# A change to a kernel

A Trainium2 kernel in raw Bass. Each change is traced through the code before it is run; then its result is given, and at the end why.

## The inputs

From the reference program:

~~~python
D_MODEL = 1024
BATCH = 1
SEQ = 256
DEPTH = 2
GRID_W = 64
CTX_LEN = 256
NORM_EPS = 1e-6
A_HEADS = 4
A_DK = 128
A_DV = 128
A_CONV = 5
A_CHUNK = 64
B_HEADS = 8
B_Q_RANK = 384
B_KV_RANK = 256
B_NOPE = 64
B_ROPE = 32
B_DV = 64
B_QBLOCK = 128
ROPE_THETA = 10000.0
C_HEADS = 16
C_DH = D_MODEL // C_HEADS
WIN_R = 8
WIN_C = 16
D_FF = 2816
N_EXPERTS = 8
TOP_K = 2
D_FF_EXPERT = 3584
N_EVEN = (DEPTH + 1) // 2
N_ODD = DEPTH // 2
IN_SPLITS = (A_HEADS * A_DK, A_HEADS * A_DK, A_HEADS * A_DV, A_HEADS * A_DV, 2 * A_HEADS, 2 * A_HEADS, B_Q_RANK, B_KV_RANK, B_ROPE)
IN_DIM = sum(IN_SPLITS)
MIX_OUT = A_HEADS * A_DV + B_HEADS * B_DV
kernel_name = 'hybrid_gdn_mla_nat_moe_dit'
F32 = jnp.float32
_drawn_inputs = setup_inputs
def setup_inputs(seed: int = 0) -> dict:
    key = jax.random.key(seed)
    ks = iter(list(jax.random.split(key, 40)))
    D = D_MODEL
    nrm = lambda shape, scale: jax.random.normal(next(ks), shape, F32) * scale
    gain = lambda shape: 1.0 + 0.02 * jax.random.normal(next(ks), shape, F32)
    dt = jnp.exp(jax.random.uniform(next(ks), (N_EVEN, 2, A_HEADS), F32, math.log(1e-3), math.log(1e-1)))
    return {
        'x': nrm((BATCH, SEQ, D), 1.0),
        'c': nrm((BATCH, D), 1.0),
        'ctx': nrm((BATCH, CTX_LEN, D), 1.0),
        'c_ctx': nrm((D,), 1.0),
        'ada_w': nrm((DEPTH, D, 6 * D), 0.5 * D ** -0.5),
        'ada_b': nrm((DEPTH, 6 * D), 0.01),
        'norm_g': gain((DEPTH, 2, D)),
        'ev_w_in': nrm((N_EVEN, D, IN_DIM), D ** -0.5),
        'ev_conv_w': nrm((N_EVEN, A_CONV, 2 * A_HEADS * A_DK + A_HEADS * A_DV), A_CONV ** -0.5),
        'ev_a_log': jnp.log(jax.random.uniform(next(ks), (N_EVEN, 2, A_HEADS), F32, 1.0, 16.0)),
        'ev_dt_bias': dt + jnp.log(-jnp.expm1(-dt)),
        'ev_gdn_norm_g': gain((N_EVEN, A_DV)),
        'ev_q_norm_g': gain((N_EVEN, B_Q_RANK)),
        'ev_w_uq': nrm((N_EVEN, B_Q_RANK, B_HEADS * (B_NOPE + B_ROPE)), B_Q_RANK ** -0.5),
        'ev_kv_norm_g': gain((N_EVEN, B_KV_RANK)),
        'ev_w_ukv': nrm((N_EVEN, B_KV_RANK, B_HEADS * (B_NOPE + B_DV)), B_KV_RANK ** -0.5),
        'ev_w_out': nrm((N_EVEN, MIX_OUT, D), MIX_OUT ** -0.5),
        'ev_ffn_wg': nrm((N_EVEN, D, D_FF), D ** -0.5),
        'ev_ffn_wu': nrm((N_EVEN, D, D_FF), D ** -0.5),
        'ev_ffn_wd': nrm((N_EVEN, D_FF, D), D_FF ** -0.5),
        'od_w_qkv': nrm((N_ODD, D, 3 * D), D ** -0.5),
        'od_rpb': nrm((N_ODD, C_HEADS, 2 * WIN_R - 1, 2 * WIN_C - 1), 0.1),
        'od_w_out': nrm((N_ODD, D, D), D ** -0.5),
        'od_router': nrm((N_ODD, D, N_EXPERTS), D ** -0.5),
        'od_exp_wg': nrm((N_ODD, N_EXPERTS, D, D_FF_EXPERT), D ** -0.5),
        'od_exp_wu': nrm((N_ODD, N_EXPERTS, D, D_FF_EXPERT), D ** -0.5),
        'od_exp_wd': nrm((N_ODD, N_EXPERTS, D_FF_EXPERT, D), D_FF_EXPERT ** -0.5),
        'final_norm_g': gain((D,)),
    }
def setup_inputs(seed=0):
    import zlib
    import numpy as np
    out = dict(_drawn_inputs(seed))
    spreads = {}
    factors = {'ev_a_log': 2.788,
     'ev_gdn_norm_g': 38.884,
     'ev_q_norm_g': 8.0,
     'ev_kv_norm_g': 8.0,
     'od_rpb': 45.304,
     'final_norm_g': 10.055}
    for name, (base, spread) in spreads.items():
        noise = np.random.default_rng([zlib.crc32(name.encode()), seed]).standard_normal(out[name].shape)
        drawn = base * np.exp(spread * noise) if base else spread * noise
        out[name] = __import__('jax').numpy.asarray(drawn.astype(out[name].dtype))
    for name, factor in factors.items():
        out[name] = (out[name] * factor).astype(out[name].dtype)
    return out
~~~

## The kernel

This version passes the check below. Parts that the changes do not touch are left out, as marked.

~~~python
import math
from contextlib import ExitStack
import concourse.bass as bass
import numpy as np
from concourse import mybir
P = 128
D = 1024
KB = D // P
L = 256
NT = 2 * L // P
T = 2 * L
EPS = 1e-6
# ... lines 13 to 18 left out
GRID_W, WIN_C, WIN_R = 64, 16, 8
# ... lines 20 to 22 left out
E, FFE = 8, 3584
# ... lines 24 to 33 left out
IDENT, UP, LO, SLO, SUP, LEV5, LEV6, ROT, IOTA, SMALL = range(10)
N_CONST = 10
R_C, R_NG, R_CONV, R_QG, R_KVG = 0, 16, 48, 108, 111
WAVES = E + 3
# ... lines 38 to 46 left out
def constants():
# ... lines 48 to 71 left out
    col = GRID_W - 1 - i % GRID_W
# ... lines 73 to 76 left out
def build(nc, A, out):
    f32, i32, f32r = mybir.dt.float32, mybir.dt.int32, mybir.dt.float32r
    ALU, ACT, AX = mybir.AluOpType, mybir.ActivationFunctionType, mybir.AxisListType
    ctx = ExitStack()
    with ctx:
# ... lines 82 to 94 left out
        X = sb("X", [P, NT, D])
        ZS = sb("ZS", [P, NT, 512], parts=[(0, NT * 512)])
        YB = sb("YB", [P, 4, T], parts=[(0, 4 * T)])
        CM = sb("CM", [P, N_CONST, P])
# ... lines 99 to 108 left out
        ONE = sb("ONE", [P, P])
# ... lines 110 to 118 left out
        SELM = sb("SELM", [P, 2, E])
        WR = sb("WR", [P, 2, WAVES + 1])
        WG = sb("WG", [P, 2, WAVES + 1])
        RF = sb("RF", [P, 4])
        RI = sb("RI", [P, 4], i32)
        RFB = sb("RFB", [P, WAVES])
        RIB = sb("RIB", [P, WAVES], i32)
# ... lines 126 to 157 left out
        RTMP = HB[:, 2560:3072].rearrange("p (a t) -> p a t", a=2)
# ... lines 159 to 196 left out
        SELT = ZS[:, 1, 0:2 * P].rearrange("p (a b) -> p a b", a=2)
# ... lines 198 to 213 left out
        PS = ctx.enter_context(nc.psum_tensor("PS", [P, 8, 512], f32))
# ... lines 215 to 393 left out
        rt_mm, rt_ev, rk_mm, rt_tab = (sem(n) for n in ("router_mm", "router_step", "rank_mm", "wave_tables"))
        SHIFT_MM, LOGITS_MM, TURNED_MM = 1, 2, 3
        WEIGHTS_EV, LOGITS_EV, GAP_EV, CHOICE_EV, KINDS_EV = 1, 2, 3, 4, 5
        e_sel, e_gmm, e_gev, e_tr, e_trev = (sem(n) for n in ("sel_ready", "gather_mm", "gathered", "sel_transposed",
                                                             "sel_t_ready"))
        e_grp, e_silu, e_h, e_htr, e_htev, e_y, e_sc, e_add, e_zero = (sem(n) for n in (
# ... lines 400 to 408 left out
        def _(sp):
# ... lines 410 to 415 left out
            def load_constants():
                sp.dma_start(CM[:, 1:, :].rearrange("p a b -> p (a b)"), A["masks"][:, P:]).then_inc(s_const, 16)
# ... lines 418 to 489 left out
            sp.wait_ge(rt_tab, 2)
            waves = sp.value_load(RI[0:1, 0:1], min_val=E, max_val=WAVES)
# ... lines 492 to 495 left out
            for t in range(2):
                sp.wait_ge(fin_ok, t + 1)
                sp.dma_start(out[0, t * P:t * P + P, :], X[:, t, :]).then_inc(s_out, 16)
            sp.wait_ge(s_out, 32)
        @block.gpsimd
        def _(pool):
            def seq(ins, count=[0]):
                count[0] += 1
                ins.then_inc(pool_seq, 1)
                pool.wait_ge(pool_seq, count[0])
            pool.memset(ROWSB[:, :], 0.0).then_inc(rows_zero, 1)
            pool.memset(ST[:, :, :], 0.0).then_inc(rows_zero, 1)
            pool.memset(ONE[:, :], 1.0).then_inc(done["pool"], 1)
# ... lines 509 to 527 left out
            pool.nop().then_inc(done["pool"], 1)
# ... lines 529 to 536 left out
            pool.nop().then_inc(x_ok, 1)
# ... lines 538 to 545 left out
            pool.nop().then_inc(done["pool"], 1)
# ... lines 547 to 554 left out
            pool.nop().then_inc(done["pool"], 1)
# ... lines 556 to 592 left out
            pool.nop().then_inc(done["pool"], 1)
# ... lines 594 to 597 left out
            def window(i):
# ... lines 599 to 601 left out
                pool.tensor_tensor(v, v, m, ALU.add).then_inc(bias_ok, 1)
# ... lines 603 to 607 left out
            pool.nop().then_inc(done["pool"], 1)
        @block.scalar
        def _(act):
            def seq(ins, count=[0]):
                count[0] += 1
                ins.then_inc(act_seq, 1)
                act.wait_ge(act_seq, count[0])
# ... lines 615 to 622 left out
            act.dma_start(CM[:, IDENT, :], A["masks"][:, IDENT * P:IDENT * P + P]).then_inc(s_ident, 16)
# ... lines 624 to 634 left out
            act.dma_start(X[:, 0:2, :], A["x"][0].rearrange("(t p) n -> p t n", p=P)).then_inc(s_x, 16)
            act.dma_start(X[:, 2:4, :], A["ctx"][0].rearrange("(t p) n -> p t n", p=P)).then_inc(s_x, 16)
# ... lines 637 to 653 left out
            def norm(stage, n, nt0, xn, nxt=None):
                begin(act, "act", stage)
                act.wait_ge(norm_rstd, ("norm0", "norm1", "norm2").index(stage) + 1)
                for i in range(n):
                    if i >= 2:
                        act.wait_ge(norm_tr, nt0 + i - 1)
                    act.activation(xn(i), X[:, i, :], ACT.Copy, scale=SS[:, 16 + i:17 + i]).then_inc(xn_ready, 1)
# ... lines 661 to 669 left out
                act.nop().then_inc(done["act"], 1)
            begin(act, "act", "norm0")
            act.wait_ge(norm_rstd, 1)
            for i in range(NT):
                if i >= 2:
                    act.wait_ge(norm_tr, i - 1)
                act.activation(XN[:, i % 2, :], X[:, i, :], ACT.Copy, scale=SS[:, 16 + i:17 + i]).then_inc(xn_ready, 1)
# ... lines 677 to 681 left out
            act.nop().then_inc(done["act"], 1)
# ... lines 683 to 719 left out
            act.activation(GB8[:, :, 0, :], GB8[:, :, 0, :], ACT.Ln, bias=ONE[:, 0:1]).then_inc(sp_ln, 1)
# ... lines 721 to 725 left out
            act.activation(SS[:, 0:16], PS[:, 7, 0:16], ACT.Sqrt, bias=EPSC[:, 1:2], scale=float(DK)).then_inc(l2_sd, 1)
            act.activation(SS[:, 16:32], PS[:, 7, 16:32], ACT.Sqrt, bias=EPSC[:, 0:1]).then_inc(l2_sd, 1)
            act.wait_ge(tok_z, NT)
            act.nop().then_inc(done["act"], 1)
            act.wait_ge(l2_sd, 2)
            act.nop().then_inc(done["act"], 1)
# ... lines 732 to 750 left out
            act.nop().then_inc(done["act"], 1)
# ... lines 752 to 762 left out
            act.nop().then_inc(done["act"], 1)
            def attention(pairs, base, pm, pt, depth, scale):
# ... lines 765 to 786 left out
                act.nop().then_inc(done["act"], 1)
# ... lines 788 to 793 left out
            def expand(s):
                for d in dirs:
# ... lines 796 to 798 left out
                    for q in range(4):
                        r = slice(32 * q, 32 * q + 32)
# ... lines 801 to 803 left out
            act.nop().then_inc(done["act"], 1)
# ... lines 805 to 813 left out
            for s in range(NT):
                level_ready(6, s)
                for d in dirs:
                    t = TILE_OF[d][s]
                    act.wait_ge(g_kqS, pair(1, d, s))
                    for h in range(4):
                        hs = slice(h * DK, h * DK + DK)
# ... lines 821 to 839 left out
            act.nop().then_inc(done["act"], 1)
# ... lines 841 to 854 left out
            for t in range(NT):
                tile = slice(t * P, t * P + P)
# ... lines 857 to 861 left out
            act.nop().then_inc(done["act"], 1)
# ... lines 863 to 874 left out
            act.nop().then_inc(done["act"], 1)
# ... lines 876 to 895 left out
            act.nop().then_inc(done["act"], 1)
# ... lines 897 to 901 left out
            act.nop().then_inc(done["act"], 1)
# ... lines 903 to 914 left out
            act.nop().then_inc(done["act"], 1)
# ... lines 916 to 924 left out
            def square(i):
                act.wait_ge(out_ev, 2 * NT + 2 + i + 1)
                seq(act.activation(QB[:, 0:D], X[:, i, :], ACT.Square, accum_out=SS[:, i:i + 1]))
# ... lines 928 to 938 left out
            for i in range(2):
                act.activation(X[:, 2 + i, :], X[:, i, :], ACT.Copy, scale=SS[:, 16 + i:17 + i]).then_inc(xn_ready, 1)
            act.wait_ge(gb_ready, 4)
            act.wait_ge(xn_ready, 14)
            act.wait_ge(rt_ev, GAP_EV)
            act.activation(RTB[:, 80:82], RTB[:, 82:84], ACT.Exp).then_inc(rt_e, 1)
# ... lines 945 to 954 stand in the diff
                        act.wait_ge(e_h, NGR * w + s - 1)
                    act.activation(SE[0:64, s % 2, :], PS[64:P, 2 + s % 2, 0:GROUP], ACT.Silu)
                    act.activation(SE[64:P, s % 2, :], PS[0:64, s % 2, 0:GROUP], ACT.Silu).then_inc(e_silu, 1)
                def hidden_columns(p):
                    act.wait_ge(e_htr, NPAIR * w + p + 1)
                    act.activation(HET[:, 7 * p:7 * p + 7, :].rearrange("p a b -> p (a b)"),
# ... lines 961 to 967 stand in the diff
                    if p:
                        hidden_columns(p - 1)
# ... lines 970 to 976 stand in the diff
                        last = act.activation(YE[r0:r0 + 64, 0, 512 * n:512 * n + 512],
                                              PS[64 * n:64 * n + 64, bank, :], ACT.Copy)
                    return last
# ... lines 980 to 985 stand in the diff
                act.wait_ge(fin_x, i + 1)
                seq(act.activation(QB[:, 0:D], X[:, i, :], ACT.Square, accum_out=SS[:, i:i + 1]))
# ... lines 988 to 990 left out
        def _(dve):
            def seq(ins, count=[0]):
                count[0] += 1
                ins.then_inc(dve_seq, 1)
                dve.wait_ge(dve_seq, count[0])
            def end(ins):
                ins.then_inc(done["dve"], 1)
# ... lines 998 to 1003 left out
            dve.nop().then_inc(done["dve"], 1)
            def ada_rows(l, g):
                dve.wait_ge(ada_mm, 12 * l + 4 * g + 4)
                dve.tensor_tensor(MOD[:, g, :], PS[:, 4 + g, :], BADD[:, g, :], ALU.add).then_inc(mod_rows, 1)
# ... lines 1008 to 1011 left out
            def ada_norm(l, which):
                sh, sc = ((0, 0), (0, 2)) if which == 0 else ((1, 2), (2, 0))
                ng = SM[:, R_NG + (2 * l + which) * KB:R_NG + (2 * l + which + 1) * KB]
                for r in range(2):
                    for c in range(2):
                        to = slice(4 * c, 4 * c + 4)
                        dve.scalar_tensor_tensor(AB[:, which, r, 0, to], MT[:, sc[0], :, sc[1] + c, r], 1.0,
                                                 ng[:, to], ALU.add, ALU.mult)
                        last = dve.tensor_copy(AB[:, which, r, 1, to], MT[:, sh[0], :, sh[1] + c, r])
                return last
            def x_low(i, nt0, high):
                tile = slice(i * P, i * P + P)
# ... lines 1024 to 1029 left out
            def norm(stage, n, nt0, l, which, dst, high=None):
# ... lines 1031 to 1034 left out
                for i in range(n):
                    dve.wait_ge(norm_tr, nt0 + i + 1)
                    for k in range(KB):
                        r = i // 2
                        last = dve.tensor_scalar(dst[:, k, i * P:i * P + P],
                                                 PS[:, 2 * (i % 2) + k // 4, (k % 4) * P:(k % 4) * P + P],
                                                 AB[:, which, r, 0, k:k + 1], AB[:, which, r, 1, k:k + 1],
                                                 ALU.mult, ALU.add)
# ... lines 1043 to 1048 left out
                dve.nop().then_inc(done["dve"], 1)
# ... lines 1050 to 1066 left out
            def modulate(k):
                for r in range(2):
                    v = hT[:, k, r * L:r * L + L]
                    last = dve.tensor_scalar(v, v, AB[:, 0, r, 0, k:k + 1], AB[:, 0, r, 1, k:k + 1], ALU.mult, ALU.add)
# ... lines 1071 to 1080 left out
            dve.nop().then_inc(done["dve"], 1)
            begin(dve, "dve", "win")
            dve.memset(CIN, 0.0).then_inc(cin_zero, 1)
            for b in range(12):
# ... lines 1085 to 1088 left out
                for j in range(TAPS):
# ... lines 1090 to 1093 left out
                    else:
                        ins = dve.scalar_tensor_tensor(acc, of, w, acc, ALU.mult, ALU.add)
                        if j < TAPS - 1:
                            seq(ins)
                ins.then_inc(conv_done, 1)
            dve.wait_ge(conv_done, 12)
            dve.nop().then_inc(done["dve"], 1)
            begin(dve, "dve", "tok")
            for j in range(NT, 3 * NT):
# ... lines 1103 to 1106 left out
                if j == 2 * NT - 1:
# ... lines 1108 to 1110 left out
                    dve.tensor_tensor(GB8[:, :, 2, :], P2[:, :, 0:8], dt, ALU.add).then_inc(sp_in, 1)
# ... lines 1112 to 1120 left out
            seq(dve.scalar_tensor_tensor(GB8[:, :, 2, :], GB8[:, :, 2, :], 0.0, GB8[:, :, 0, :], ALU.max, ALU.add))
# ... lines 1122 to 1127 left out
            dve.nop().then_inc(done["dve"], 1)
# ... lines 1129 to 1152 left out
            dve.nop().then_inc(done["dve"], 1)
# ... lines 1154 to 1169 left out
            for j in range(H_B + 1):
# ... lines 1171 to 1174 left out
                ins = dve.tensor_tensor(v, v, RTMP[rs, j % 2, :], ALU.add)
                ins.then_inc(rot_ev, 1)
# ... lines 1177 to 1182 left out
            dve.nop().then_inc(done["dve"], 1)
            def attention(pairs, base, pm, add_bias, out_of, scale):
# ... lines 1185 to 1212 left out
                dve.nop().then_inc(done["dve"], 1)
# ... lines 1214 to 1221 left out
            dve.nop().then_inc(done["dve"], 1)
            begin(dve, "dve", "gdn")
            def expand(s):
                for d in dirs:
# ... lines 1226 to 1228 left out
                    for q in range(4):
                        r = slice(32 * q, 32 * q + 32)
# ... lines 1231 to 1243 left out
            for s in range(NT):
                for d in dirs:
# ... lines 1246 to 1249 left out
                    for h in range(4):
                        v = VBETA[:, h, :] if d == 0 else VTOK[:, t, h * DK:h * DK + DK]
                        last = dve.scalar_tensor_tensor(DIR[d]["R"][:, h, :], PS[:, 4 * d, h * DK:h * DK + DK],
                                                        NBE[:, d, t, h:h + 1], v, ALU.mult, ALU.add)
# ... lines 1254 to 1260 left out
                for d in dirs:
                    b, t = DIR[d], TILE_OF[d][s]
                    dve.wait_ge(g_o, both(d, s + 1))
                    for h in range(4):
                        last = dve.scalar_tensor_tensor(b["S"][:, h, :], b["S"][:, h, :], EG[:, d, 2, t, h:h + 1],
                                                        PS[:, 4 * d, h * DK:h * DK + DK], ALU.mult, ALU.add)
                    last.then_inc(g_So, 1)
                    dve.wait_ge(g_qe, both(d, s + 1))
                    dve.tensor_tensor(OD[:, d, t, :], OD[:, d, t, :], PS[:, 4 * d + 1, :], ALU.add).then_inc(g_So, 1)
# ... lines 1270 to 1273 left out
            dve.nop().then_inc(done["dve"], 1)
            begin(dve, "dve", "gout")
            for t in range(NT):
                dve.tensor_tensor(OD[:, 0, t, :], OD[:, 0, t, :], OD[:, 1, t, :], ALU.add).then_inc(go_sum, 1)
            dve.wait_ge(go_sd, 1)
            seq(dve.reciprocal(SS[:, 32:48], SS[:, 16:32]))
            for t in range(NT):
                for h in range(4):
                    hs = slice(h * DK, h * DK + DK)
# ... lines 1283 to 1291 left out
            dve.nop().then_inc(done["dve"], 1)
            def add_out(stage, base, nt):
                dve.wait_ge(gb_ready, 1 if stage == "out0" else 3)
                for i in range(2 * nt):
                    n, t = i // nt, i % nt
                    cols = slice(512 * n, 512 * n + 512)
                    dve.wait_ge(out_mm, base + i + 1)
                    seq(dve.tensor_tensor(ZS[:, i % 2, :], PS[:, i % 4, :], GB[:, t // 2, cols], ALU.mult))
                    dve.tensor_tensor(X[:, t, cols], X[:, t, cols], ZS[:, i % 2, :], ALU.add).then_inc(out_ev, 1)
# ... lines 1301 to 1303 left out
            dve.nop().then_inc(done["dve"], 1)
# ... lines 1305 to 1326 left out
            for n in range(2):
                for t in range(NT):
                    dve.wait_ge(down_mm, NDOWN + NT * n + t)
                    cols = slice(512 * n, 512 * n + 512)
                    seq(dve.tensor_tensor(ZS[:, t % 2, :], PS[:, 4 * n + t, :], GB[:, t // 2, cols], ALU.mult))
                    dve.tensor_tensor(X[:, t, cols], X[:, t, cols], ZS[:, t % 2, :], ALU.add).then_inc(down_ev, 1)
            dve.wait_ge(down_ev, 2 * NT)
            dve.nop().then_inc(done["dve"], 1)
# ... lines 1335 to 1341 left out
            dve.nop().then_inc(done["dve"], 1)
            begin(dve, "dve", "natt")
            def add_bias(i, v):
                dve.wait_ge(bias_ok, i + 1)
                seq(dve.scalar_tensor_tensor(v[:, :, 0:L], BM[:, i % NBIAS, :, :], float(DH) ** 0.5, v[:, :, 0:L],
                                             ALU.mult, ALU.add))
            attention(N_PAIRS, NM, PC, add_bias, lambda h, t: turned(OC[:, h, t * P:t * P + P]), DH ** -0.5)
            begin(dve, "dve", "out1")
            rc = RTB[:, 256:320].rearrange("p (e k) -> p e k", e=E)
            rw = RW[:, :, :].rearrange("p k e -> p e k")
            def modulation(i):
                return AB[:, 1, 0, i, :].rearrange("p (a k) -> p a k", a=1).to_broadcast([P, E, KB])
            seq(dve.tensor_tensor(rc, rw, modulation(1), ALU.mult))
            seq(dve.tensor_reduce(RTB[:, 320:328], rc, AX.X, ALU.add))
# ... lines 1356 to 1362 stand in the diff
            dve.reciprocal(SS[:, 16:18], SS[:, 8:10]).then_inc(norm_rstd, 1)
            def r8(at, n=2):
                return RTB[:, at:at + 8 * n].rearrange("p (t e) -> p t e", t=n)
# ... lines 1366 to 1370 left out
            dve.tensor_copy(LGT, PS[0:E, 0, 0:L]).then_inc(rt_ev, 1)
            seq(dve.tensor_scalar(PRIO, CM[:, IOTA, 0:8], -1.0, 8.0, ALU.mult, ALU.add))
            def pick(mx, pk):
                seq(dve.tensor_reduce(mx, LG, AX.X, ALU.max))
                for t in range(2):
                    seq(dve.scalar_tensor_tensor(TMP[:, t, :], LG[:, t, :], mx[:, t:t + 1], PRIO, ALU.is_equal, ALU.mult))
                seq(dve.tensor_reduce(RTB[:, 88:90], TMP, AX.X, ALU.max))
                for t in range(2):
                    seq(dve.tensor_scalar(pk[:, t, :], TMP[:, t, :], RTB[:, 88 + t:89 + t], None, ALU.is_equal))
            dve.wait_ge(rt_mm, TURNED_MM)
            dve.wait_ge(norm_rstd, 4)
            for t in range(2):
                last = dve.scalar_tensor_tensor(LG[:, t, :], PS[:, 1, 8 * t:8 * t + 8], SS[:, 16 + t:17 + t], RCON,
                                                ALU.mult, ALU.add)
            seq(last)
            pick(M1, PK1)
            seq(dve.scalar_tensor_tensor(LG, PK1, -3e38, LG, ALU.mult, ALU.add))
            pick(M2, PK2)
            dve.tensor_tensor(RTB[:, 82:84], M2, M1, ALU.subtract).then_inc(rt_ev, 1)
            seq(dve.tensor_tensor(SELM[:, :, :], PK1, PK2, ALU.add))
            dve.nop().then_inc(rt_ev, 1)
            def select(col, kind):
                for t in range(2):
                    if kind == 0:
                        last = dve.tensor_scalar(SEL[:, t, :], CM[:, IOTA, :], WR[:, t, col], None, ALU.is_equal)
                    else:
                        last = dve.tensor_scalar(SEL[:, 2 + t, :], CM[:, IOTA, :], WR[:, t, col], WG[:, t, col],
                                                 ALU.is_equal, ALU.mult)
                last.then_inc(e_sel, 1)
            def take_rows(n):
                for half in range(2):
                    dve.wait_ge(e_gmm, 2 * n + half + 1)
                    for k in range(4 * half, 4 * half + 4):
                        last = dve.tensor_scalar(XG[:, k, :], PS[:, half, (k % 4) * P:(k % 4) * P + P],
                                                 AB[:, 1, 0, 0, k:k + 1], AB[:, 1, 0, 1, k:k + 1], ALU.mult, ALU.add)
                    last.then_inc(e_gev, 1)
            dve.wait_ge(rk_mm, 1)
            RK = WR[:, :, 0:E]
            for t in range(2):
                last = dve.scalar_tensor_tensor(RK[:, t, :], PS[:, 2, 8 * t:8 * t + 8], 1.0, SELM[:, t, :], ALU.add,
                                                ALU.mult)
            seq(last)
# ... lines 1413 to 1418 stand in the diff
            dve.wait_ge(rt_e, 1)
            G1, G2 = RTB[:, 90:92], RTB[:, 92:94]
            seq(dve.tensor_scalar(G1, RTB[:, 80:82], 1.0, None, ALU.add))
            take_rows(0)
            dve.wait_ge(rt_mm, LOGITS_MM)
            dve.memset(ACC, 0.0).then_inc(e_add, 4)
# ... lines 1425 to 1429 left out
            WT = WG[:, :, 0:E]
            for t in range(2):
                last = dve.tensor_scalar(TMP[:, t, :], PK1[:, t, :], G1[:, t:t + 1], None, ALU.mult)
            seq(last)
            for t in range(2):
                last = dve.scalar_tensor_tensor(WT[:, t, :], PK2[:, t, :], G2[:, t:t + 1], TMP[:, t, :], ALU.mult, ALU.add)
# ... lines 1436 to 1449 stand in the diff
            def each(v):
# ... lines 1451 to 1487 stand in the diff
                        dve.wait_ge(e_htr, NPAIR * w + s // 2 - 1)
                    to = HE[s // 2 % 2][:, GROUP * (s % 2):GROUP * (s % 2) + GROUP]
                    dve.tensor_tensor(to[64:P, :], SE[0:64, s % 2, :], PS[0:64, 2 + s % 2, 0:GROUP], ALU.mult)
                    dve.tensor_tensor(to[0:64, :], SE[64:P, s % 2, :], PS[64:P, s % 2, 0:GROUP],
                                      ALU.mult).then_inc(e_h, 1)
# ... lines 1493 to 1501 stand in the diff
            seq(last)
            for i in range(4):
                cols = slice(512 * (i % 2), 512 * (i % 2) + 512)
                dve.wait_ge(e_sc, 4 * waves + i + 1)
                seq(dve.tensor_tensor(ACC[:, i // 2, cols], PS[:, SCB[i], :], GE[:, cols], ALU.mult))
                last = dve.tensor_tensor(X[:, i // 2, cols], X[:, i // 2, cols], ACC[:, i // 2, cols], ALU.add)
# ... lines 1508 to 1511 left out
            for t in range(2):
                dve.wait_ge(fin_sd, t + 1)
                seq(dve.reciprocal(SS[:, 16 + t:17 + t], SS[:, 8 + t:9 + t]))
                dve.scalar_tensor_tensor(X[:, t, :], X[:, t, :], SS[:, 16 + t:17 + t], FG, ALU.mult,
                                         ALU.mult).then_inc(fin_ok, 1)
        @block.tensor
        def _(pe):
            mm = pe.matmul
            def end():
                pe.nop().then_inc(done["pe"], 1)
            def ident(n=P):
                return CM[0:n, IDENT, 0:n]
# ... lines 1524 to 1528 left out
            def ada_products(l, i):
                g, q = i // 4, i % 4
                w = wait_chunk(pe, first[f"ada{l}_{i}"])
                for k in range(2):
                    for c in range(4):
                        last = mm(PS[32 * c:32 * c + 32, 4 + g, :], ST[:, 2 * q + k, :],
# ... lines 1535 to 1546 left out
            def split_mm(to, parts, ks, n_k, **where):
                for k in ks:
                    (wh, wl), (mh, ml) = parts(k)
                    mm(to, wl, mh, start=(k == 0), stop=False)
                    mm(to, wh, ml, start=False, stop=False)
                    last = mm(to, wh, mh, start=False, stop=(k == n_k - 1))
# ... lines 1553 to 1579 left out
            for k in range(KB):
                high, low = unit_parts(pe, ("win", 0))
                pe.wait_ge(x_ready, k + 1)
                last = split_mm(PS[:, 0, :], lambda k: ((high[:, k, 0:P], low[:, k, 0:P]), x_parts("win", k, slice(0, T))),
                                [k], KB)
            last.then_inc(win_mm, 1)
            for b in range(1, 12):
# ... lines 1587 to 1589 left out
                blk = slice((b % 2) * P, (b % 2) * P + P)
                split_mm(PS[:, b % 4, :], lambda k: ((high[:, k, blk], low[:, k, blk]), x_parts("win", k, slice(0, T))),
# ... lines 1592 to 1596 left out
            def by_tokens(key, x_of, n, free, done_mm):
                for half in range(2):
                    high, low = unit_parts(pe, (key, half))
                    for t in range(NT):
                        if half == 0 and free(t):
                            pe.wait_ge(*free(t))
                        last = split_mm(PS[:, t, 0:n],
                                        lambda k: (x_of(k, slice(t * P, t * P + P)),
# ... lines 1605 to 1610 left out
            for c in range(3):
                by_tokens(f"tok{c}", lambda k, cols: x_parts("win", k, cols), TOKC[c][1],
                          lambda t: ((cin_ready, 9 + t), (tok_z, t + 1), (tok_ev, t + 1))[c], tok_mm)
                if c:
                    for b in range(4 * c - 4, 4 * c):
                        pe.wait_ge(l2_sq, b + 1)
                        for t in range(NT):
                            last = mm(PS[:, 7, 4 * b + t:4 * b + t + 1], SQ[:, b % 4, t * P:t * P + P], ONE[:, 0:1],
# ... lines 1619 to 1627 left out
            for b in range(8):
                if b >= 4:
                    pe.wait_ge(l2_ok, b - 3)
                for t in range(NT):
                    last = mm(PS[:, 2 + b % 4, t * P:t * P + P],
# ... lines 1633 to 1638 left out
            after = [CM[:, SLO, :], CM[:, SUP, :]]
            for d in dirs:
                for i, lhs in enumerate((CM[:, UP if d == 0 else LO, :], after[d], ONE[:, :])):
                    last = mm(PS[:, 7, 48 * d + 16 * i:48 * d + 16 * i + 16].rearrange("p (t h) -> p t h", t=NT), lhs,
                              GB8[:, :, 0, 4 * d:4 * d + 4], start=True, stop=True)
                last.then_inc(a_sum, 1)
            for v in range(2 * NT):
                t, d = v // 2, v % 2
                tc = slice(t * P, t * P + P)
# ... lines 1648 to 1653 left out
                mm(PS[:, 4 + 2 * d, :], after[d], GU[d].rearrange("p h n -> p (h n)"), start=True, stop=True).then_inc(a_seg, 1)
# ... lines 1655 to 1696 left out
            for j in range(H_B + 1):
# ... lines 1698 to 1700 left out
                mm(PS[0:QD, 4 + j % 2, 0:L], CM[0:QD, ROT, 0:QD], of, start=True, stop=True).then_inc(rot_mm, 1)
# ... lines 1702 to 1790 left out
            for s in range(NT):
                for d in dirs:
                    b, t = DIR[d], TILE_OF[d][s]
                    tc = slice(t * P, t * P + P)
# ... lines 1795 to 1830 left out
            def gate_rows(g, c0, n, bank=4):
                for r in range(n):
                    for c in range(2):
                        q = 32 * (c0 + c) + r
                        last = mm(PS[:, bank + 2 * r + c, :], ident()[:, q:q + 1].to_broadcast([P, P]), MOD[:, g, :],
# ... lines 1836 to 1851 left out
            for f in range(FF // P):
# ... lines 1853 to 1855 left out
                for u in range(2):
                    last = split_mm(PS[:, 2 * (f % 2) + u, :],
                                    lambda k: ((high[:, k, u, :], low[:, k, u, :]), x_parts("up", k, slice(0, T))),
# ... lines 1859 to 1867 left out
            for j in range(NDOWN):
                high, low = unit_parts(pe, ("down", j))
                pe.wait_ge(h2_low, j + 1)
                for n in range(2):
                    for t in range(NT):
                        tile, cols = slice(t * P, t * P + P), slice(512 * n, 512 * n + 512)
# ... lines 1874 to 1885 left out
            for i in range(16):
# ... lines 1887 to 1890 left out
                blk = slice((i % 2) * P, (i % 2) * P + P)
                split_mm(PS[:, i % 4, 0:n], lambda k: ((high[:, k, blk], low[:, k, blk]), x_parts("up", k, slice(0, n))),
# ... lines 1893 to 1898 left out
            def scores(h, a, t, n):
                rs = slice(64 * a, 64 * a + 64)
# ... lines 1901 to 1905 left out
            for i in range(4):
                n, t = i // 2, i % 2
                w = wait_chunk(pe, first["out1"] + n)
                for k in range(KB):
                    last = mm(PS[:, i, :], OC[:, k, t * P:t * P + P], w[:, k, :], start=(k == 0), stop=(k == KB - 1))
                last.then_inc(out_mm, 1)
            for t in range(2):
                pe.wait_ge(gb_ready, 3 + t)
                pe.wait_ge(out_ev, 2 * NT + 2 + t + 1)
                for k in range(KB):
                    last = pe.transpose(PS[:, 4 + 2 * t + k // 4, (k % 4) * P:(k % 4) * P + P], X[:, t, k * P:k * P + P],
                                        ident())
                last.then_inc(norm_tr, 1)
                if t == 0:
                    pe.wait_ge(rt_ev, WEIGHTS_EV)
                    mm(PS[:, 2, 32:40], ONE[:, :], RTB[:, 320:328], start=True, stop=True).then_inc(rt_mm, 1)
            pe.wait_ge(ft_act, 2)
            for t in range(2):
# ... lines 1924 to 1926 left out
                for k in range(KB):
                    last = mm(PS[0:E, 0, t * P:t * P + P], RW[:, k, :], fT[:, k, t * P:t * P + P], start=(k == 0),
                              stop=(k == KB - 1))
            last.then_inc(rt_mm, 1)
            pe.wait_ge(rt_ev, LOGITS_EV)
            for t in range(2):
# ... lines 1933 to 1944 stand in the diff
                pe.wait_ge(arrived_e[at], (16 * (NEC // RING_E)) * w + 16 * (i // RING_E + 1))
                return view
            def gather(n, half):
                for k in range(4 * half, 4 * half + 4):
                    for t in range(2):
                        last = mm(PS[:, half, (k % 4) * P:(k % 4) * P + P], X[:, 2 + t, k * P:k * P + P],
# ... lines 1951 to 1957 stand in the diff
                           stop=True).then_inc(e_sc, 1)
            pe.wait_ge(e_sel, 1)
            pe.wait_ge(xn_ready, 14)
# ... lines 1961 to 1967 stand in the diff
                        pe.wait_ge(e_htev, NPAIR * w + p)
                    for j in range(7):
                        last = pe.transpose(PS[:, 4 + j // 4, (j % 4) * P:(j % 4) * P + P],
                                            HE[p % 2].rearrange("p (i k) -> p k i", k=7)[:, j, :], ident())
                    last.then_inc(e_htr, 1)
                def gate_up(c, rows, part, wgu):
                    for k in range(4):
                        for u in range(2):
                            at, bank, r0 = (64 * u, c, 0) if rows == 0 else (64 - 64 * u, 2 + c, 64)
                            last = mm(PS[at:at + 64, bank, 0:GROUP], XG[:, 4 * part + k, r0:r0 + 64],
# ... lines 1978 to 1980 left out
                for p in range(NPAIR):
                    for part in range(2):
# ... lines 1983 to 1987 left out
                        with pe.If(more > 0):
# ... lines 1989 to 1996 left out
                            pe.wait_ge(e_h, NGR * w + 2 * p)
                        if p + part == 0:
# ... lines 1999 to 2006 stand in the diff
                            last.then_inc(e_tr, 1)
                        if part == 0 and p:
# ... lines 2009 to 2015 left out
                for q in range(NPAIR):
                    halves_of = [arrive(w, 2 * NUP + 2 * q + i).rearrange("p (a n) -> p a n", n=512) for i in range(2)]
                    pe.wait_ge(e_htev, NPAIR * w + q + 1)
                    def down(bank, r0):
                        for i in range(2):
                            for a in range(7):
                                k, n = (7 * i + a) // 2, (7 * i + a) % 2
                                last = mm(PS[64 * n:64 * n + 64, bank, :], HET[:, 7 * q + k, r0:r0 + 64],
                                          halves_of[i][:, a, :], start=(q + k == 0), stop=(q == NPAIR - 1 and k == 6))
                        return last
                    with pe.If(more > 0):
# ... lines 2027 to 2037 stand in the diff
        "ev_gdn_norm_g", "ev_q_norm_g", "ev_w_uq", "ev_kv_norm_g", "ev_w_ukv", "ev_w_out", "ev_ffn_wg", "ev_ffn_wu",
        "ev_ffn_wd", "od_w_qkv", "od_rpb", "od_w_out", "od_router", "od_exp_wg", "od_exp_wu", "od_exp_wd",
        "final_norm_g")
def kernel(**inputs):
# ... lines 2042 to 2045 left out
    for name, a in list(zip(_CONSTS, constants())) + [(n, inputs[n]) for n in _INS]:
        a = np.ascontiguousarray(a)
        arrays[f"in_{name}"] = a
        A[name] = nc.dram_tensor(f"in_{name}", a.shape, mybir.dt.from_np(a.dtype), kind="ExternalInput").ap()
    out = nc.dram_tensor("out", (1, L, D), mybir.dt.float32, kind="ExternalOutput").ap()
# ... lines 2051 to 2053 left out
~~~

## The check

Each version is built for the chip and then run in the instruction-level simulator with its race detector on. The run must end, and the outputs must be finite and agree with the reference within bounds. A version can fail by a data race, a semaphore race, a deadlock, NaN or inf, wrong values, a read of memory that it has not written, or a refusal by the build. The simulator fills memory that was never written with NaN and refuses most reads of bytes that still belong to an earlier tile. The race detector takes semaphore waits and drains, with what follows from them, as order. Queue order serves between TensorE's matmuls and transposes, except in the row-tile case below; on another engine it does not order a compute instruction's write after an earlier compute instruction's read, whatever the distance. It also counts as data races, when nothing orders them, two engines on one PSUM bank and 32-partition quadrant, reads included; two matmuls from different row tiles of one tiling mode into one bank and quadrant; and two Pool instructions in which different Q7 cores both read or both write the same 16 partitions, the cores being counted from each operand's start partition. A wait on an engine's compute instruction covers its earlier compute instructions. Most reads of SBUF or PSUM bytes last written under another tensor's name are refused, padding included.

## Change 1, to the kernel above

~~~diff
--- before.py
+++ after.py
@@ -945,10 +945,7 @@
             act.wait_ge(rt_e, 1)
             act.nop().then_inc(done["act"], 1)
             act.wait_ge(e_zero, 1)
-            act.wait_ge(rt_tab, 2)
-            waves = act.value_load(RI[0:1, 0:1], min_val=E, max_val=WAVES)
-            with act.Fori(0, waves) as w:
-                more = act.value_load(RIB[0:1, bass.ds(w, 1)], min_val=0, max_val=1)
+            def wave(w, more, scattering):
                 def silu(s):
                     act.wait_ge(e_grp, NGR * w + s + 1)
                     if s >= 2:
@@ -961,7 +958,8 @@
                                    PS[:, 4:6, :].rearrange("p a b -> p (a b)")[:, 0:7 * P], ACT.Copy).then_inc(e_htev, 1)
                 for p in range(NPAIR):
                     if p == 0:
-                        act.wait_ge(e_sc, 4 * w + 4)
+                        if scattering:
+                            act.wait_ge(e_sc, 4 * w + 4)
                         act.wait_ge(e_tr, w + 1)
                         act.activation(SELT, PS[:, 6, 0:2 * P].rearrange("p (a b) -> p a b", a=2),
                                        ACT.Copy).then_inc(e_trev, 1)
@@ -970,7 +968,8 @@
                     silu(2 * p)
                     silu(2 * p + 1)
                 hidden_columns(NPAIR - 1)
-                act.wait_ge(rt_tab, 2)
+                if scattering:
+                    act.wait_ge(rt_tab, 2)
                 act.wait_ge(dn_mm, NPAIR * w + NPAIR)
                 def take_y(bank, r0):
                     for n in range(2):
@@ -980,6 +979,12 @@
                 with act.If(more > 0):
                     take_y(7, 64)
                 take_y(6, 0).then_inc(e_y, 1)
+            act.wait_ge(rt_ev, KINDS_EV)
+            wave(0, act.value_load(RIB[0:1, 0:1], min_val=0, max_val=1), False)
+            act.wait_ge(rt_tab, 2)
+            waves = act.value_load(RI[0:1, 0:1], min_val=E, max_val=WAVES)
+            with act.Fori(1, waves) as w:
+                wave(w, act.value_load(RIB[0:1, bass.ds(w, 1)], min_val=0, max_val=1), True)
             act.nop().then_inc(done["act"], 1)
             act.activation(SS[:, 20:21], EPSC[:, 0:1], ACT.Sqrt)
             for i in range(2):
@@ -1356,7 +1361,6 @@
             dve.tensor_tensor(rw, rw, modulation(0), ALU.mult).then_inc(rt_ev, 1)
             dve.memset(YE, 0.0)
             add_out("out1", 2 * NT, 2)
-            dve.memset(SELT, 0.0).then_inc(e_y, 1)
             dve.wait_ge(norm_tr, 14)
             dve.tensor_copy(fT[:, 0:4, P:2 * P], PS[:, 6, :].rearrange("p (k t) -> p k t", k=4)).then_inc(norm_ev, 1)
             dve.wait_ge(norm_sd, 4)
@@ -1413,6 +1417,7 @@
             seq(dve.tensor_scalar(RK, RK, -1.0, None, ALU.add))
             select(slice(0, 1), 0)
             CNT = RTB[:, 328:336]
+            dve.wait_ge(rk_mm, 2)
             seq(dve.tensor_copy(CNT, PS[:, 2, 16:24]))
             seq(dve.tensor_scalar(RFB[:, 0:E], CNT, float(P // 2), None, ALU.is_gt))
             dve.tensor_copy(RIB[:, 0:E], RFB[:, 0:E]).then_inc(rt_ev, 1)
@@ -1436,14 +1441,6 @@
             seq(last)
             select(slice(0, 1), 1)
             OV, ORD = RTB[:, 104:112], RTB[:, 112:120]
-            seq(dve.tensor_scalar(OV, CNT, float(P), None, ALU.is_gt))
-            dve.memset(WR[:, :, WAVES:WAVES + 1], -1.0)
-            dve.memset(WG[:, :, WAVES:WAVES + 1], 0.0)
-            seq(dve.memset(ORD, 0.0))
-            for e in range(1, E):
-                seq(dve.tensor_tensor(ORD[:, e:e + 1], ORD[:, e - 1:e], OV[:, e - 1:e], ALU.add))
-            seq(dve.tensor_reduce(RF[:, 0:1], OV, AX.X, ALU.add))
-            seq(dve.tensor_scalar(RF[:, 0:1], RF[:, 0:1], float(E), None, ALU.add))
             J = WAVES - E
             def by_expert(at):
                 return RTB[:, at:at + 8 * J].rearrange("p (j e) -> p j e", j=J)
@@ -1451,37 +1448,47 @@
                 return v.rearrange("p (a e) -> p a e", a=1).to_broadcast([P, J, E])
             OH, EX, PR, PG = by_expert(128), by_expert(152), [by_expert(176 + 24 * t) for t in range(2)], \
                 [by_expert(224 + 24 * t) for t in range(2)]
-            for j in range(J):
-                ins = dve.scalar_tensor_tensor(OH[:, j, :], ORD, float(j), OV, ALU.is_equal, ALU.mult)
-            seq(ins)
-            ins = dve.tensor_tensor(EX, OH, each(CM[:, IOTA, 0:8]), ALU.mult)
-            for t in range(2):
-                dve.scalar_tensor_tensor(PR[t], each(RK[:, t, :]), float(1 - P), OH, ALU.add, ALU.mult)
-                ins = dve.tensor_tensor(PG[t], each(WT[:, t, :]), OH, ALU.mult)
-            seq(ins)
-            dve.tensor_reduce(RF[:, 1:1 + J], EX, AX.X, ALU.add)
-            for t in range(2):
-                dve.tensor_reduce(WG[:, t, E:WAVES], PG[t], AX.X, ALU.add)
-                ins = dve.tensor_reduce(WR[:, t, E:WAVES], PR[t], AX.X, ALU.add)
-            seq(ins)
-            for t in range(2):
-                dve.tensor_scalar(WR[:, t, E:WAVES], WR[:, t, E:WAVES], -1.0, None, ALU.add)
-            seq(dve.tensor_scalar(OV, CNT, float(P + P // 2), None, ALU.is_gt))
-            for j in range(J):
-                ins = dve.scalar_tensor_tensor(OH[:, j, :], ORD, float(j), OV, ALU.is_equal, ALU.mult)
-            seq(ins)
-            seq(dve.tensor_reduce(RFB[:, E:WAVES], OH, AX.X, ALU.add))
-            dve.tensor_copy(RIB[:, E:], RFB[:, E:]).then_inc(rt_tab, 1)
-            dve.tensor_copy(RI[:, 0:4], RF[:, 0:4]).then_inc(rt_tab, 1)
-            dve.wait_ge(rt_tab, 2)
-            waves = dve.value_load(RI[0:1, 0:1], min_val=E, max_val=WAVES)
+            def overflow_order():
+                seq(dve.tensor_scalar(OV, CNT, float(P), None, ALU.is_gt))
+                dve.memset(WR[:, :, WAVES:WAVES + 1], -1.0)
+                dve.memset(WG[:, :, WAVES:WAVES + 1], 0.0)
+                seq(dve.memset(ORD, 0.0))
+                for e in range(1, E):
+                    seq(dve.tensor_tensor(ORD[:, e:e + 1], ORD[:, e - 1:e], OV[:, e - 1:e], ALU.add))
+                seq(dve.tensor_reduce(RF[:, 0:1], OV, AX.X, ALU.add))
+                seq(dve.tensor_scalar(RF[:, 0:1], RF[:, 0:1], float(E), None, ALU.add))
+            def overflow_rows():
+                for j in range(J):
+                    ins = dve.scalar_tensor_tensor(OH[:, j, :], ORD, float(j), OV, ALU.is_equal, ALU.mult)
+                seq(ins)
+                ins = dve.tensor_tensor(EX, OH, each(CM[:, IOTA, 0:8]), ALU.mult)
+                for t in range(2):
+                    dve.scalar_tensor_tensor(PR[t], each(RK[:, t, :]), float(1 - P), OH, ALU.add, ALU.mult)
+                    ins = dve.tensor_tensor(PG[t], each(WT[:, t, :]), OH, ALU.mult)
+                seq(ins)
+            def overflow_tables():
+                dve.tensor_reduce(RF[:, 1:1 + J], EX, AX.X, ALU.add)
+                for t in range(2):
+                    dve.tensor_reduce(WG[:, t, E:WAVES], PG[t], AX.X, ALU.add)
+                    ins = dve.tensor_reduce(WR[:, t, E:WAVES], PR[t], AX.X, ALU.add)
+                seq(ins)
+                for t in range(2):
+                    dve.tensor_scalar(WR[:, t, E:WAVES], WR[:, t, E:WAVES], -1.0, None, ALU.add)
+                seq(dve.tensor_scalar(OV, CNT, float(P + P // 2), None, ALU.is_gt))
+                for j in range(J):
+                    ins = dve.scalar_tensor_tensor(OH[:, j, :], ORD, float(j), OV, ALU.is_equal, ALU.mult)
+                seq(ins)
+                seq(dve.tensor_reduce(RFB[:, E:WAVES], OH, AX.X, ALU.add))
+                dve.tensor_copy(RIB[:, E:], RFB[:, E:]).then_inc(rt_tab, 1)
+                dve.tensor_copy(RI[:, 0:4], RF[:, 0:4]).then_inc(rt_tab, 1)
             def add_scattered(n):
                 for i in range(4):
                     dve.wait_ge(e_sc, 4 * n + i + 1)
                     v = ACC[:, i // 2, 512 * (i % 2):512 * (i % 2) + 512]
                     dve.tensor_tensor(v, v, PS[:, SCB[i], :], ALU.add).then_inc(e_add, 1)
-            with dve.Fori(0, waves) as w:
-                add_scattered(w)
+            def wave(w, col, scattering, between):
+                if scattering:
+                    add_scattered(w)
                 for s in range(NGR):
                     dve.wait_ge(e_silu, NGR * w + s + 1)
                     if s >= 4 and s % 2 == 0:
@@ -1493,9 +1500,16 @@
                     if s == 1:
                         dve.wait_ge(e_tr, w + 1)
                         for kind in range(2):
-                            select(bass.ds(w + 1, 1), kind)
+                            select(col, kind)
+                    if s in between:
+                        between[s]()
                 take_rows(w + 1)
-            dve.wait_ge(e_add, 4 * waves + 4)
+            wave(0, slice(1, 2), False, {1: overflow_order, 2: overflow_rows, 3: overflow_tables})
+            dve.wait_ge(rt_tab, 2)
+            waves = dve.value_load(RI[0:1, 0:1], min_val=E, max_val=WAVES)
+            with dve.Fori(1, waves) as w:
+                wave(w, bass.ds(w + 1, 1), True, {})
+            dve.wait_ge(e_add, 4 * waves)
             for t in range(2):
                 seq(dve.tensor_tensor(ACC[:, t, :], ACC[:, t, :], GE, ALU.mult))
                 last = dve.tensor_tensor(X[:, t, :], X[:, t, :], ACC[:, t, :], ALU.add)
@@ -1933,12 +1947,11 @@
                 last = pe.transpose(PS[:, 1, 8 * t:8 * t + 8], LGT[:, t * P:t * P + P], ident(E))
             last.then_inc(rt_mm, 1)
             pe.wait_ge(rt_ev, CHOICE_EV)
-            mm(PS[:, 2, 0:8], CM[:, SUP, :], SELM[:, 0, :], start=True, stop=True)
-            mm(PS[:, 2, 8:16], CM[:, SUP, :], SELM[:, 1, :], start=True, stop=False)
-            mm(PS[:, 2, 8:16], ONE[:, :], SELM[:, 0, :], start=False, stop=True)
+            mm(PS[:, 2, 0:16], CM[:, SUP, :], SELM[:, :, :].rearrange("p t e -> p (t e)"), start=True, stop=False)
+            mm(PS[:, 2, 8:16], ONE[:, :], SELM[:, 0, :], start=False, stop=True).then_inc(rk_mm, 1)
             mm(PS[:, 2, 16:24], ONE[:, :], SELM[:, 0, :], start=True, stop=False)
             mm(PS[:, 2, 16:24], ONE[:, :], SELM[:, 1, :], start=False, stop=True).then_inc(rk_mm, 1)
-            pe.wait_ge(rk_mm, 1)
+            pe.wait_ge(rk_mm, 2)
             end()
             def arrive(w, i):
                 at, view = expert_slot(i)
@@ -1951,7 +1964,7 @@
                                   SEL[:, t, :], start=(t == 0), stop=(t == 1))
                 last.then_inc(e_gmm, 1)
             def scatter(n):
-                pe.wait_ge(e_y, n + 1)
+                pe.wait_ge(e_y, n)
                 for t in range(2):
                     for c in range(2):
                         mm(PS[:, SCB[2 * t + c], :], SELT[:, t, :], YE[:, 0, 512 * c:512 * c + 512], start=True,
@@ -1961,7 +1974,8 @@
             gather(0, 0)
             gather(0, 1)
             pe.wait_ge(rt_ev, KINDS_EV)
-            def wave(w, more):
+            pe.nop().then_inc(e_sc, 4)
+            def wave(w, more, scattering):
                 def columns(p):
                     pe.wait_ge(e_h, NGR * w + 2 * p + 2)
                     if p:
@@ -1999,8 +2013,9 @@
                             pe.wait_ge(e_gev, 2 * w + 2)
                         gate_up(1, 0, part, wgu).then_inc(e_grp if part else gu_mm, 1)
                         if part == 0 and p == 0:
-                            scatter(w)
-                            pe.wait_ge(e_add, 4 * w + 8)
+                            if scattering:
+                                scatter(w)
+                                pe.wait_ge(e_add, 4 * w + 4)
                             pe.wait_ge(e_sel, 2 * w + 2)
                             for t in range(2):
                                 last = pe.transpose(PS[:, 6, t * P:t * P + P], SEL[:, 2 + t, :], ident())
@@ -2027,11 +2042,11 @@
                         down(7, 64)
                     down(6, 0).then_inc(dn_mm, 1)
             for w in range(E - 1):
-                wave(w, pe.value_load(RIB[0:1, w:w + 1], min_val=0, max_val=1))
+                wave(w, pe.value_load(RIB[0:1, w:w + 1], min_val=0, max_val=1), w > 0)
             pe.wait_ge(rt_tab, 2)
             waves = pe.value_load(RI[0:1, 0:1], min_val=E, max_val=WAVES)
             with pe.Fori(E - 1, waves) as w:
-                wave(w, pe.value_load(RIB[0:1, bass.ds(w, 1)], min_val=0, max_val=1))
+                wave(w, pe.value_load(RIB[0:1, bass.ds(w, 1)], min_val=0, max_val=1), True)
             scatter(waves)
 _CONSTS = ("masks", "rope", "window")
 _INS = ("x", "c", "ctx", "c_ctx", "ada_w", "ada_b", "norm_g", "ev_w_in", "ev_conv_w", "ev_a_log", "ev_dt_bias",
~~~

### Trace

1. Hunks in order.
- H1 (ACT): the `Fori(0, waves)` body becomes `wave(w, more, scattering)`; the `rt_tab` wait and value loads leave its front.
- H2 (ACT): `e_sc >= 4w+4` only when scattering; guards the read of `PS[:, 6]` and the write of `SELT`.
- H3 (ACT): inner `rt_tab` wait only when scattering.
- H4 (ACT): `rt_ev >= KINDS_EV`, wave 0 peeled with `RIB[0:1, 0:1]`, then `rt_tab`, `Fori(1, waves)`.
- H5 (DVE): `memset(SELT, 0.0).then_inc(e_y, 1)` removed.
- H6 (DVE): `rk_mm >= 2` before `CNT` reads `PS[:, 2, 16:24]`.
- H7, H8 (DVE): overflow code wrapped in three functions (`OV`, `ORD`, `OH`, `RF`, `WR`, `WG`, `RFB`, `RIB`, `RI`, `rt_tab`); `add_scattered` conditional.
- H9 (DVE): wave 0 peeled with the overflow functions at s = 1, 2, 3; final wait `e_add >= 4*waves`.
- H10 (PE): rank matmuls into bank 2 regrouped; `rk_mm` incremented twice; PE waits 2.
- H11 (PE): `scatter` waits `e_y >= n`.
- H12 (PE): `pe.nop().then_inc(e_sc, 4)`.
- H13 (PE): scatter conditional; `e_add >= 4w+4`.
- H14 (PE): wave 0 called without scattering.

2. H10, values. Matmul 1 writes columns 0:16 with `start=True`: SUP times `SELM` for both tiles, a [128, 16] fp32 operand in SBUF, legal. Matmul 2 has `start=False` on 8:16, whose bits matmul 1 set, so it adds ONE times `SELM[:, 0, :]`. Matmul 3 has `start=True` on 16:24; the Trainium skill, page "PSUM — Partial Sum Buffer", states that this clears the bits of the bank and not the data, and nothing later accumulates on 0:16. Matmul 4 adds on 16:24. The sums equal the old ones. Columns 0:8 get no `stop=True` matmul of their own; the same page gives the last-matmul flag no effect on hardware, and any builder check on it is not printed.

3. H10 with H6, order on bank 2. PE runs:
- matmul 1 (0:16), no increment;
- matmul 2 (8:16), `.then_inc(rk_mm, 1)`, value 1;
- matmul 3 (16:24), no wait in front;
- matmul 4 (16:24), `.then_inc(rk_mm, 1)`, value 2.

DVE keeps the unchanged line `dve.wait_ge(rk_mm, 1)` and then reads `PS[:, 2, 8 * t:8 * t + 8]` for t = 0, 1, columns 0:8 and 8:16, all 128 partitions. Before the change value 1 came from the last matmul into bank 2, so all writes were complete. Now value 1 covers matmuls 1 and 2 only. Is the read ordered against matmuls 3 and 4? The new `dve.wait_ge(rk_mm, 2)` stands after `seq(last)`, the `RK` decrement and `select(slice(0, 1), 0)`, so it follows the read. PE has no wait between matmul 2 and matmul 3, and its earlier wait, `rt_ev >= CHOICE_EV`, is met before DVE reaches the read. Neither side waits for the other. The columns are disjoint, but the output of matmuls 3 and 4 spans 128 partitions (`ONE[:, :]` has 128 columns), so all four quadrants of bank 2 are shared. The same skill page states that a different address in the same bank and quadrant still collides, and the check counts two engines on one bank and quadrant as a data race. The pair is unordered whatever the schedule, and every deciding line is printed.

4. `rk_mm` as a semaphore. Both increments come from PE matmuls, which complete in program order by the Trainium skill, page "TensorE: Matmul & The Clock Gate". Value 1 is always matmul 2 and value 2 matmul 4. PE's wait for 2 is met by its own matmuls. Neither wait is ambiguous.

5. `e_y` after H5 and H11. The only increment left is `take_y(6, 0).then_inc(e_y, 1)`, one per wave. `scatter(1)` waits 1, wave 0's `YE`; `scatter(4)` waits 4; `scatter(waves)` waits `waves`. `SELT` is first read in `scatter(1)`; ACT wrote it in wave 0, earlier than the compute instruction that raised `e_y`, and a wait on an engine's compute instruction covers its earlier compute instructions. The removed memset therefore leaves no unwritten read. One wait goes with it: ACT's write of `SELT`, which lies in `ZS[:, 1, 0:256]`, must follow the reads of `ZS` in `add_out`. ACT waits `rt_ev >= KINDS_EV`, raised by a later DVE instruction, which covers them.

6. `e_sc`. The nop gives 4, `scatter(n)` gives 4n+1 to 4n+4. DVE `add_scattered(1)` waits 5, 6, 7, 8; ACT wave 1 waits 8; the tail waits `4*waves+i+1`, met by `scatter(waves)`. With waves = 8: 4 + 7·4 = 32 after wave 7, and 33 to 36 from the last scatter. The counts agree. The nop is no completion signal, but no wait uses a value of 4 or less.

7. `e_add`. The `ACC` memset gives 4. `add_scattered(1)` gives 5 to 8, `add_scattered(w)` reaches 4w+4. PE after `scatter(1)` waits 8; after `scatter(7)` waits 32. The old count had `add_scattered(0)` reaching 8, hence 4w+8. The final wait `4*waves` is 32 for waves = 8, the value after wave 7. No deadlock arises here.

8. Wave 0 on PE without the `e_add` wait. It now waits `e_sel >= 2` and transposes into bank 6. The last printed read of bank 6 is the DVE copy into `fT`, earlier than the select that raises `e_sel`, so it is covered. ACT's use of bank 6 around `ft_act` is left out.

9. Overflow functions inside DVE wave 0. At s = 1 `select(slice(1, 2), kind)` reads `WR[:, t, 1]` and `WG[:, t, 1]`, written before under `seq`. `overflow_order` writes column 11, `overflow_tables` columns 8:11, disjoint from column 1. `OV` is rewritten at s = 3 after its reads at s = 2 were closed by `seq(ins)`; `OH` is rewritten after the `seq` following `PG`. `NGR` is left out; the test `s >= 4` shows that s = 3 is reached. ACT reads `RTB[:, 82:84]` only, apart from these ranges.

10. Cycle on `rt_tab`. DVE raises it at s = 3 of wave 0, needing `e_silu >= 4` and `e_tr >= 1`. ACT wave 0 has no `rt_tab` wait; PE waits after wave 6. SP waits `rt_tab >= 2` before the dynamic part; the lines that issue the weights of waves 0 to 7, and which engine issues them, are left out. `RIB[0:1, 0:1]` is written by the copy that raises `KINDS_EV`, the fifth `rt_ev` increment, and `RIB[:, E:]` is disjoint.

11. Weighing. The recounted semaphores `e_y`, `e_sc`, `e_add` and `rk_mm` agree on first, middle and last trips. The certain fault is step 3: DVE reads bank 2 after `rk_mm >= 1` while matmuls 3 and 4 write bank 2 unordered. It lies in the router, ahead of all waves, so it precedes any possible `rt_tab` stall of step 10, which rests on unseen lines. The forecast is a PSUM bank conflict reported as a data race.

Verdict before the run: it fails with a data race (chance of passing: 6 in 100).

### Result

The version failed with a data race.

~~~text
PsumBankConflict: PSUM bank conflict (core 0): DVE READ(PS) and the earlier PE WRITE(PS) both use PSUM bank 2, partitions 0-31, and nothing orders them: the earlier instruction is PE instruction #4411 and engine DVE is only synchronized with PE instructions through #4409.
Prior Instruction I-9714 :  PE Matmult out=[dt.float32@PS_set+1040:[[4096, 128], [1, 8]]] in=[dt.float32@SELM_set+8:[[16, 128], [1, 8]], dt.float32@ONE_set:[[128, 128], [1, 128]]] start_tensor_calc=False stop_tensor_calc=True tile_size=(128, 128) tile_position=(0, 0)  update:S[rank_mm]++1
Current Instruction I-4276 : DVE TensorScalarPtr wait:S[rank_mm]>=1 out=[dt.float32@WR_set:[[24, 128], [1, 8]]] in=[dt.float32@PS_set+1024:[[4096, 128], [1, 8]], 1, dt.float32@SELM_set:[[16, 128], [1, 8]]] op0=AluOpType.add reverse0=False op1=AluOpType.mult reverse1=False apply_transpose=False is_tensor_scalar_addr=False is_scalar_tensor_tensor=True is_tensor_tensor_scan=False negate_second_output=False 
~~~

## Trying a fix

Step 3 found it: PE #4411, at PS+1040, is matmul 4; #4409, behind rank_mm>=1, is matmul 2; DVE reads from PS+1024. Matmuls 3 and 4 must follow that read. Waiting for `e_sel` 1 before matmul 3 supplies this and keeps the early release of the ranks.

~~~diff
--- before.py
+++ after.py
@@ -1950,4 +1950,5 @@
             mm(PS[:, 2, 0:16], CM[:, SUP, :], SELM[:, :, :].rearrange("p t e -> p (t e)"), start=True, stop=False)
             mm(PS[:, 2, 8:16], ONE[:, :], SELM[:, 0, :], start=False, stop=True).then_inc(rk_mm, 1)
+            pe.wait_ge(e_sel, 1)
             mm(PS[:, 2, 16:24], ONE[:, :], SELM[:, 0, :], start=True, stop=False)
             mm(PS[:, 2, 16:24], ONE[:, :], SELM[:, 1, :], start=False, stop=True).then_inc(rk_mm, 1)
~~~

The first `select` raises `e_sel` after both rank reads, so matmuls 3 and 4 follow them, and `rk_mm` 2 orders the `CNT` read. No cycle arises: that `select` needs only `rk_mm` 1. Columns 0:8 are still read without a stop flag, and faults in the peeled wave may have been hidden behind the router. The printed counts agree, which makes a pass likelier than not. Chance of passing: 77 in 100.

The patched version passed the check.

The run confirms that ordering matmuls 3 and 4 after the rank read closes the race; the patched version was not run on a chip. The patch cures the fault and keeps the early ranks, but gives up overlap: both count matmuls now wait also for the `RK` decrement and the first `select`. "Matmuls 3 and 4 must follow that read" is too strong: DVE could instead wait for `rk_mm` 2 before it.

## Why change 1 failed

The rule comes from the check and agrees with the Trainium skill, page "PSUM — Partial Sum Buffer": two engines may not use one bank and quadrant at once, even at disjoint columns. In the original kernel the only `rk_mm` increment stood on the last of the rank and count matmuls, so value 1 covered every one of their writes to bank 2.

On a chip (not run), an overlap in time would, by that page, raise `PSUM_COLLISION` and can give the reader wrong ranks.

The trace in hindsight. Step 3 decided it, and the counts of steps 5 to 7 recount correctly. Steps 8, 9 and 10 rested on left-out lines (bank 6 around `ft_act`, `NGR`, the weight loads), and the builder doubt in step 2 on a check that is not printed. The patched version keeps the printed lines those steps trace, so the check, in its build and its simulator run, met no `rt_tab` stall, no bank 6 race, and no refusal over columns 0:8 lacking `stop=True`.

To carry over. When a semaphore increment moves to an earlier matmul so that a reader can start sooner, check whether the matmuls that follow, up to one that waits for the reader, write the PSUM bank and a quadrant that the reader uses; there even disjoint columns collide.
